# A change to a kernel

A Trainium2 kernel in Tile for eight cores. Each change is traced through the code before it is run; then its result is given, and at the end why.

## The inputs

From the reference program:

~~~python
D_MODEL = 1024
BATCH = 1
SEQ = 512
DEPTH = 2
GRID_W = 64
CTX_LEN = 256
HEAD_DIM = 64
NORM_EPS = 1e-6
POOL_WIDTH = D_MODEL // 4
POOL_WINDOWS = (2, 4, 8, 16)
POOL_GROUP = POOL_WIDTH // 4
GLA_WIDTH = D_MODEL // 4
GLA_DK = 64
GLA_DV = 64
GLA_HEADS = GLA_WIDTH // GLA_DV
GLA_GATE_RANK = 16
GLA_GATE_NORM = 16.0
GLA_CHUNK = 64
ATTN_WIDTH = D_MODEL // 2
ATTN_Q_HEADS = ATTN_WIDTH // HEAD_DIM
ATTN_KV_HEADS = ATTN_Q_HEADS // 4
ATTN_KV_WIDTH = ATTN_KV_HEADS * HEAD_DIM
Q_BLOCK = 128
ROPE_THETA = 10000.0
MLP_HIDDEN = 4 * D_MODEL
IN_SIZES = (POOL_WIDTH,
            GLA_HEADS * GLA_DK, GLA_HEADS * GLA_DK,
            GLA_WIDTH, GLA_WIDTH,
            GLA_GATE_RANK, GLA_GATE_RANK,
            ATTN_WIDTH, ATTN_KV_WIDTH, ATTN_KV_WIDTH)
IN_WIDTH = sum(IN_SIZES)
MIX_WIDTH = POOL_WIDTH + GLA_WIDTH + ATTN_WIDTH
kernel_name = "hybrid_pool_gla_gqa_prefix_dit"
_drawn_inputs = setup_float32
def setup_float32(seed: int = 0) -> dict:
    key = jax.random.key(0)
    ks = jax.random.split(key, 20)
    D = D_MODEL
    nrm = lambda k, shape, scale: jax.random.normal(k, shape, jnp.float32) * scale
    return {
        "x": nrm(ks[0], (BATCH, SEQ, D), 1.0),
        "c": nrm(ks[1], (BATCH, D), 1.0),
        "ctx": nrm(ks[2], (BATCH, CTX_LEN, D), 1.0),
        "c_ctx": nrm(ks[3], (D,), 1.0),
        "w_mod": nrm(ks[4], (DEPTH, D, 6 * D), 0.5 * D ** -0.5),
        "b_mod": nrm(ks[5], (DEPTH, 6 * D), 0.01),
        "g_mix": 1.0 + nrm(ks[6], (DEPTH, D), 0.05),
        "w_in": nrm(ks[7], (DEPTH, D, IN_WIDTH), D ** -0.5),
        "w_pool": nrm(ks[8], (DEPTH, 4, POOL_GROUP, POOL_GROUP), POOL_GROUP ** -0.5),
        "s_pool": 1.0 + nrm(ks[9], (DEPTH, POOL_WIDTH), 0.1),
        "w_gate": nrm(ks[10], (DEPTH, 2, GLA_GATE_RANK, GLA_HEADS * GLA_DK), GLA_GATE_RANK ** -0.5),
        "b_gate": nrm(ks[11], (DEPTH, 2, GLA_HEADS * GLA_DK), 0.1),
        "g_gla": 1.0 + nrm(ks[12], (DEPTH, GLA_DV), 0.05),
        "g_q": 1.0 + nrm(ks[13], (DEPTH, HEAD_DIM), 0.05),
        "g_k": 1.0 + nrm(ks[14], (DEPTH, HEAD_DIM), 0.05),
        "w_out": nrm(ks[15], (DEPTH, MIX_WIDTH, D), MIX_WIDTH ** -0.5),
        "g_mlp": 1.0 + nrm(ks[16], (DEPTH, D), 0.05),
        "w_up": nrm(ks[17], (DEPTH, D, MLP_HIDDEN), D ** -0.5),
        "w_down": nrm(ks[18], (DEPTH, MLP_HIDDEN, D), MLP_HIDDEN ** -0.5),
        "g_final": 1.0 + nrm(ks[19], (D,), 0.05),
    }
def setup_float32(seed=0):
    import zlib
    import numpy as np
    out = dict(_drawn_inputs(seed))
    spreads = {}
    factors = {'ctx': 2.845,
     'g_mix': 3.336,
     's_pool': 3.017,
     'b_gate': 8.0,
     'g_gla': 8.0,
     'g_q': 8.0,
     'g_k': 8.0,
     'g_mlp': 3.409}
    for name, (base, spread) in spreads.items():
        noise = np.random.default_rng([zlib.crc32(name.encode()), seed]).standard_normal(out[name].shape)
        drawn = base * np.exp(spread * noise) if base else spread * noise
        out[name] = __import__('jax').numpy.asarray(drawn.astype(out[name].dtype))
    for name, factor in factors.items():
        out[name] = (out[name] * factor).astype(out[name].dtype)
    return out
def setup_inputs():
    return {k: jnp.asarray(v).astype(jnp.bfloat16) for k, v in setup_float32(0).items()}
~~~

## The kernel

This version passes the check below. Parts that the changes do not touch are left out, as marked.

~~~python
import math
import numpy as np
from concourse import mybir
import concourse.bass as bass
RG = [list(range(8))]
F32, F16, BF16 = mybir.dt.float32, mybir.dt.float16, mybir.dt.bfloat16
U16 = mybir.dt.uint16
ACTF = mybir.ActivationFunctionType
ALU = mybir.AluOpType
AX = mybir.AxisListType
CORES = ("core_a", "core_b", "hbm")
SC = 16.0
EPS = 1e-6
def input_shard_spec():
    return {
        "x": (None, None, CORES),
        "ctx": (None, None, CORES),
        "b_mod": (None, None),
        "g_mix": (None, CORES),
        "g_mlp": (None, CORES),
        "g_final": (CORES,),
        "s_pool": (None, CORES),
# ... lines 23 to 53 left out
    same = (jj // 64) == (ii // 64)
    jc, ic = jj % 64, ii % 64
    trif = same * ((jc <= ic) * 1.0 - (jc <= 31))
    trib = same * ((jc <= 31) * 1.0 - (jc < ic))
    ch = (jj // 64) == np.arange(2)[None]
    g4 = np.concatenate([ch * (jc <= 31), ch * (jc > 31)], 1)
# ... lines 60 to 63 left out
def kernel(tc, ins, outs):
    nc = tc.nc
    V, S, T, G, Y = nc.vector, nc.scalar, nc.tensor, nc.gpsimd, nc.sync
# ... lines 67 to 70 left out
    LAT, CTX = (0, 512), (512, 256)
    HA, HB = (0, 256), (256, 256)
    with tc.sbuf_pool(name="cst", bufs=1) as cp, tc.sbuf_pool(name="wk", bufs=1) as wk, \
            tc.psum_pool(name="pm", bufs=2) as pm:
        def ct(name, shape, dt=F32):
            return cp.tile(shape, dt, name=name)
        def st(name, shape, dt=F32, bufs=1, tag=None):
            return wk.tile(shape, dt, name=name, tag=tag or name, bufs=bufs)
        def ps(name, tag, shape=(128, 512), dt=F32):
            return pm.tile(list(shape), dt, name=name, tag=tag)
# ... lines 81 to 86 left out
        wu, wd = {}, {}
        wg = ct("wg", [32, 2, 128], BF16)
        bg = ct("bg", [1, 2, 4, 128], BF16)
# ... lines 90 to 95 left out
        def load_wm(q, l, j, hold=None):
            wm[l, j] = st(f"wm{l}{j}", [128, 8, 128], BF16, bufs=4, tag="wm")
            if hold is not None:
                G.tensor_copy(wm[l, j][0:1, 0, 0:1], hold)
            q.dma_start(out=wm[l, j][:], in_=wmr[l][:, j, :, bass.ds(pid * 128, 128)])
# ... lines 101 to 111 left out
        def load_wo(q, l, hold):
            for lo, w, base in ((0, 32, 0), (32, 32, 256), (64, 64, 512)):
                G.tensor_copy(wo[l][lo:lo + 1, 0, 0:1], hold)
                q.dma_start(out=wo[l][lo:lo + w], in_=ins["w_out"][l, base:base + 8 * w, :].rearrange("(r p) c -> p r c", p=w))
        def load_ud(q, l, hold=None):
            wu[l] = st(f"wu{l}", [128, 8, 512], BF16, tag="wu")
            wd[l] = st(f"wd{l}", [128, 4, 1024], BF16, tag="wd")
            if hold is not None:
                G.tensor_copy(wu[l][0:1, 0, 0:1], hold)
                G.tensor_copy(wd[l][0:1, 0, 0:1], hold)
            q.dma_start(out=wu[l][:], in_=ins["w_up"][l].rearrange("(k p) c -> p k c", p=128))
            q.dma_start(out=wd[l][:], in_=ins["w_down"][l].rearrange("(k p) c -> p k c", p=128))
# ... lines 124 to 126 left out
        S.dma_start(out=cc[8:16, :], in_=ins["c_ctx"].rearrange("(k p) -> k p", p=128))
        S.dma_start(out=ri[:], in_=tb["ri"][:, :])
        load_wm(Y, 0, 1)
        load_wm(Y, 0, 0)
        S.dma_start(out=xin[:, 4:6, :], in_=ins["ctx"][0].rearrange("(t p) f -> p t f", p=128))
        S.dma_start(out=xin[:, 0:4, :], in_=ins["x"][0].rearrange("(t p) f -> p t f", p=128))
# ... lines 133 to 146 left out
        trif, trib, g4 = ri[:, 256:384], ri[:, 384:512], ri[:, 512:516]
        idb = ct("idb", [128, 128], BF16)
        V.tensor_copy(idb[:], idf)
        ones16 = ct("ones16", [1, 128], BF16)
# ... lines 151 to 159 left out
        def cconst(name, val):
            t = ct(name, [128, 1], F32)
            V.memset(t[:], val)
            return t
        c_eps, c_ln16, c_nln16, c_nln8 = (cconst("c_eps", EPS), cconst("c_ln16", math.log(SC)),
                                          cconst("c_nln16", -math.log(SC)), cconst("c_nln8", -math.log(8.0)))
# ... lines 166 to 171 left out
        QT = ct("QT", [65, 768], F16)
        KT = ct("KT", [65, 768], F16)
# ... lines 174 to 176 left out
        U = [ct(f"u{i}", [128, 768], F16) for i in range(4)]
        u4, u1, u2, u3 = U
        qh, kh, kT = ct("qh", [128, 768], BF16), ct("kh", [128, 768], BF16), ct("kT", [128, 768], BF16)
        A = ct("A", [128, 6, 64], BF16)
        T2 = ct("T2", [128, 12, 64], BF16)
        a1, a2 = ct("a1", [128, 12], F32), ct("a2", [128, 12], F32)
# ... lines 183 to 185 left out
        V.tensor_scalar(out=ex[:], in0=cc[:], scalar1=-80.0, scalar2=None, op0=ALU.max)
# ... lines 187 to 190 left out
        V.tensor_tensor(out=sil[:], in0=ex[:], in1=cc[:], op=ALU.mult)
# ... lines 192 to 204 left out
        V.tensor_scalar(out=gxs[:].rearrange("p a b -> p (a b)"), in0=vT[:, 12:16], scalar1=1.0 / SC, scalar2=None, op0=ALU.mult)
# ... lines 206 to 216 left out
        isc = lambda grp: 1 if grp[0] >= 512 else 0
        def put_ss(dst, src):
            d = dst.bitcast(BF16).rearrange("p (t z) -> p t z", z=2)
            V.tensor_copy(d[:, :, 0], src)
            V.tensor_tensor(out=d[:, :, 1], in0=src, in1=d[:, :, 0], op=ALU.subtract)
# ... lines 222 to 233 left out
        def open_collective(dsts, n):
            co[0] = tc.collective(replica_groups=RG, shared_outs=[d[:] for d in dsts], sems=n)
            co[1], co[2] = co[0].__enter__(), 0
        def close_collective():
            co[0].__exit__(None, None, None)
        def send(dst, src, repeat=None, rearrange=None):
            sem = co[1].sems[co[2]]
            co[2] += 1
            kw = dict(repeat=repeat) if repeat else dict(rearrange=rearrange)
            co[1].remote_dma_broadcast_einops(dst, src, remote_sem=sem, **kw)
            co[1].wait_inc(sem, 16, acquire=[dst])
        AGP = "R p f -> S p R f"
        A2AP = "R p S f -> S p R f"
        def rstats(ssv, nt, scale, odt):
            ms = st("ms", [128, 4], bufs=2)
            V.tensor_reduce(out=ms[:, 0:nt], in_=ssv.rearrange("p r (t z) -> p t r z", z=2), axis=AX.XY, op=ALU.add)
            ln = st("lnms", [128, 4], bufs=2)
            S.activation(ln[:, 0:nt], ms[:, 0:nt], ACTF.Ln, bias=c_eps[:], scale=scale)
            r = st("rt%d" % (odt == F16), [128, 4], odt, bufs=2)
            S.activation(r[:, 0:nt], ln[:, 0:nt], ACTF.Exp, bias=c_ln16[:], scale=-0.5)
            return ln, r
        def rpipe(xg, grp):
# ... lines 256 to 269 left out
            return rB, stdr
        def shiftw(shc, w, name, mts=(0, 1, 2, 3), sw=None, mid=None):
            sw = sw or st(name, [2, 512], F16)
            n, m0 = len(mts), mts[0]
            pw = ps("pshw", "g")
            for mt in mts:
                for k in range(8):
                    T.matmul(pw[:, 2 * mt:2 * mt + 2], lhsT=w[:, k, mt * 128:(mt + 1) * 128], rhs=shc[:, k, :], start=k == 0, stop=k == 7)
            col = st("shcol", [128, 8], F16, bufs=2)
            V.tensor_copy(col[:, 2 * m0:2 * (m0 + n)], pw[:, 2 * m0:2 * (m0 + n)])
            if mid:
                mid()
            pr_ = ps("pshr", "g")
            for mt in mts:
                T.matmul(pr_[0:2, mt * 128:(mt + 1) * 128], lhsT=col[:, 2 * mt:2 * mt + 2], rhs=idf, start=True, stop=True)
            V.tensor_copy(sw[:, m0 * 128:(m0 + n) * 128], pr_[0:2, m0 * 128:(m0 + n) * 128])
            return sw
        def prefix(l, grp, xg, shw):
            c0, w = grp
            ps_ = {}
            def product(mt):
                p = ps_[mt] = ps("pin", "a" if mt % 2 else "m")
                for k in range(8):
                    T.matmul(p[:, 0:w], lhsT=wi[l][:, k, mt * 128:(mt + 1) * 128], rhs=xg[:, k, 0:w], start=k == 0, stop=False)
            def shifted(mt):
                p = ps_[mt]
                T.matmul(p[:, 0:w], lhsT=shw[-1][:, mt * 128:(mt + 1) * 128], rhs=stdr[:], start=False, stop=True)
                V.tensor_tensor(out=U[mt][:, c0:c0 + w], in0=p[:, 0:w], in1=rB[:], op=ALU.mult)
            product(0)
            if l == 0:
                yield
                rB, stdr = rpipe(xg, grp)
                product(1)
            else:
                product(1)
                rB, stdr = rpipe(xg, grp)
            yield
            if l == 0:
                product(2)
                yield
                product(3)
                yield
                for mt in range(4):
                    shifted(mt)
                return
            product(2)
            yield
            shifted(0)
            product(3)
            shifted(1)
            shifted(2)
            shifted(3)
        def gla(l, grp, kvp, needq, mixt):
            c0, w = grp
            t0, nt = c0 // 128, w // 128
            cs = slice(c0, c0 + w)
            x = "C" if c0 >= 512 else "L"
            pz = ps("pz", "g")
            T.matmul(pz[:, 0:w], lhsT=ones16[:], rhs=bg[:, l].rearrange("o r c -> o (r c)")[:, 0:w], start=True, stop=False)
            for t in range(nt):
                T.matmul(pz[:, t * 128:(t + 1) * 128], lhsT=u4[0:32, c0 + t * 128:c0 + (t + 1) * 128], rhs=wg[:, l, :],
                         start=False, stop=t == nt - 1)
            za = st("za" + x, [128, w])
            S.activation(za[:], pz[:, 0:w], ACTF.Abs)
            S.activation(za[:], za[:], ACTF.Exp, scale=-1.0)
            S.activation(za[:], za[:], ACTF.Ln, bias=1.0)
            la = st("la" + x, [128, w], F16)
            V.scalar_tensor_tensor(out=la[:], in0=pz[:, 0:w], scalar=0.0, in1=za[:], op0=ALU.min, op1=ALU.subtract)
            yield
            pD = ps("pD", "g")
            for t in range(nt):
                o = slice(t * 128, (t + 1) * 128)
                lf, lb = la[:, t * 128:t * 128 + 64], la[:, t * 128 + 64:t * 128 + 128]
                T.matmul(pD[f, o], lhsT=lf, rhs=trif, start=True, stop=True)
                T.matmul(pD[b, o], lhsT=lb, rhs=trib, start=True, stop=True)
            Dc = st("za" + x, [128, w])
            V.tensor_scalar(out=Dc[:], in0=pD[:, 0:w], scalar1=1280.0, scalar2=-1280.0, op0=ALU.min, op1=ALU.max)
            Ek = st("Ek" + x, [128, w], BF16)
            S.activation(Ek[:], Dc[:], ACTF.Exp, scale=-1.0 / 16)
            V.tensor_tensor(out=kh[f, cs], in0=u1[64:128, cs], in1=Ek[f, :], op=ALU.mult)
            V.tensor_tensor(out=kh[b, cs], in0=u1[64:128, cs], in1=Ek[b, :], op=ALU.mult)
            if needq:
                Eq = st("Eq" + x, [128, w], BF16)
                S.activation(Eq[:], Dc[:], ACTF.Exp, bias=c_nln8[:], scale=1.0 / 16)
                V.tensor_tensor(out=qh[f, cs], in0=u1[0:64, cs], in1=Eq[f, :], op=ALU.mult)
                V.tensor_tensor(out=qh[b, cs], in0=u1[0:64, cs], in1=Eq[b, :], op=ALU.mult)
            yield
            pkG = ps("pkG", "g")
            pk = pkG[:, 0:256].bitcast(BF16)
            for t in range(nt):
                T.transpose(pk[:, t * 128:(t + 1) * 128], kh[:, c0 + t * 128:c0 + (t + 1) * 128], idb[:])
            for t in range(nt):
                T.matmul(pkG[:, 256 + t * 4:260 + t * 4], lhsT=la[:, t * 128:(t + 1) * 128], rhs=g4, start=True, stop=True)
            S.copy(kT[:, cs], pk[:, 0:w])
            pGv = pkG[:, 256:256 + 4 * nt].rearrange("p (t a c) -> p t a c", a=2, c=2)
            for i, a in enumerate((a1, a2)):
                V.tensor_copy(a[:, 2 * t0:2 * (t0 + nt)].rearrange("p (t c) -> p t c", c=2), pGv[:, :, i, :])
            g12 = st("g12" + x, [128, 12])
            if c0 >= 512:
                es = slice(1, 4)
                V.tensor_tensor(out=g12[f, es], in0=a1[f, 9:12], in1=a2[f, 8:11], op=ALU.add)
                V.tensor_tensor(out=g12[b, es], in0=a2[b, 10:7:-1], in1=a1[b, 11:8:-1], op=ALU.add)
            else:
                es = slice(4, 12)
                V.tensor_tensor(out=g12[f, 4:5], in0=a1[f, 0:1], in1=a2[f, 11:12], op=ALU.add)
                V.tensor_tensor(out=g12[f, 5:12], in0=a1[f, 1:8], in1=a2[f, 0:7], op=ALU.add)
                V.tensor_tensor(out=g12[b, 4:12], in0=a2[b, 7::-1], in1=a1[b, 8:0:-1], op=ALU.add)
            S.activation(gam[:, es], g12[:, es], ACTF.Exp, scale=1.0 / 16)
            e1 = 4 if x == "C" else 12
            if needq:
                gB = st("gB" + x, [128, 32, e1])
                V.tensor_copy(gB[:], gam[:, 0:e1].unsqueeze(1).to_broadcast([128, 32, e1]))
            yield
            if needq:
                pA, pAb = ps("pAf", "g"), ps("pAb", "g")
                for t in range(nt):
                    for par in range(2):
                        c = slice(c0 + (2 * t + par) * 64, c0 + (2 * t + par) * 64 + 64)
                        o = slice(par * 64, par * 64 + 64)
                        T.matmul(pA[o, t * 64:t * 64 + 64], lhsT=kh[f, c], rhs=qh[f, c], start=True, stop=True)
                        T.matmul(pAb[o, t * 64:t * 64 + 64], lhsT=kh[b, c], rhs=qh[b, c], start=True, stop=True)
                na, a0 = nt * 64, t0 * 64
                S.copy(Af[:, a0:a0 + na], pA[:, 0:na])
                V.copy_predicated(Af[:, a0:a0 + na], mask[:].rearrange("p t i -> p (t i)")[:, 0:na], pAb[:, 0:na])
            for ctxpart in ((True, False) if x == "C" and l == 0 else (False,)):
                ne = 4 if ctxpart else 12
                for t in range(t0, t0 + nt):
                    for i in range(2):
                        kvv = kvp[i][:, 384:512] if ctxpart else kvp[i][:, 0:384]
                        kvv = kvv.rearrange("p (d e) -> p e d", e=ne)
                        vs = vz[:, t, :, i * 32:(i + 1) * 32]
                        ef = 2 * t + 5 if t < 4 else 2 * t - 7
                        eb = 11 - 2 * t
                        kf, kb = kT[:, t * 128:t * 128 + 64], kT[:, t * 128 + 64:t * 128 + 128]
                        if ef + 1 < ne:
                            T.matmul(kvv[f, ef:ef + 2, :], lhsT=kf, rhs=vs, start=True, stop=True)
                        else:
                            T.matmul(kvv[f, ef:ef + 1, :], lhsT=kf, rhs=vs[:, 0:1, :], start=True, stop=True)
                        if eb + 1 < ne:
                            T.matmul(kvv[b, eb:eb + 2, :], lhsT=kb, rhs=vs[:, ::-1, :], start=True, stop=True)
                        else:
                            T.matmul(kvv[b, eb:eb + 1, :], lhsT=kb, rhs=vs[:, 1:2, :], start=True, stop=True)
            yield
            if not needq:
                return
            Ts = st("Ts" + x, [128, 2, 32 * e1])
            for i in range(2):
                V.tensor_tensor_scan(out=Ts[:, i, :], data0=kvp[i][:, 384:512] if x == "C" else kvp[i][:, 0:384],
                                     data1=gB[:].rearrange("p d e -> p (d e)"), initial=0.0, op0=ALU.add, op1=ALU.mult)
            Tsv = Ts[:].rearrange("p h (d e) -> p e h d", e=e1)
            T2v = T2[:].rearrange("p c (h d) -> p c h d", h=2)
            if x == "C":
                V.tensor_copy(T2v[f, 8:12], Tsv[f, 0:4])
                V.tensor_copy(T2v[b, 8:12], Tsv[b, 3::-1])
            else:
                V.tensor_copy(T2v[f, 0:8], Tsv[f, 4:12])
                S.copy(T2v[b, 0:8], Tsv[b, 11:3:-1])
            yield
            po = ps("po", "g")
            T.matmul(po[0:64, 0:w], lhsT=zero16[:], rhs=bg[:, l].rearrange("o r c -> o (r c)")[:, 0:w], start=True, stop=False)
            cr = range(c0 // 64, (c0 + w) // 64)
            for c in cr:
                os_ = slice(c * 64 - c0, c * 64 - c0 + 64)
                T.matmul(po[0:64, os_], lhsT=vz[:, c // 2, c % 2, :], rhs=A[:, c // 2, :], start=False, stop=False)
            for c in cr:
                os_ = slice(c * 64 - c0, c * 64 - c0 + 64)
                T.matmul(po[0:64, os_], lhsT=T2[:, c, :], rhs=qh[:, c * 64:c * 64 + 64], start=False, stop=c == cr[-1])
            yield
            o2 = st("o2" + x, [64, w], BF16)
            S.activation(o2[:], po[0:64, 0:w], ACTF.Square)
            T.matmul(po[64:96, 0:w], lhsT=oneb[0:64, 0:32], rhs=o2[:], start=True, stop=True)
            rs = st("rs" + x, [64, w])
            o = slice(32, 64)
            S.activation(rs[o, :], po[64:96, 0:w], ACTF.Ln, bias=c_eps[64:96], scale=1.0 / 64)
            S.activation(rs[o, :], rs[o, :], ACTF.Exp, scale=-0.5)
            yield
            V.scalar_tensor_tensor(out=rs[o, :], in0=rs[o, :], scalar=gglf(l), in1=sws[x][o, :], op0=ALU.mult, op1=ALU.mult)
            for m0, mt in mixt:
                n = mt.shape[1]
                V.tensor_tensor(out=mt[o, :], in0=po[0:32, m0 - c0:m0 - c0 + n], in1=rs[o, m0 - c0:m0 - c0 + n], op=ALU.mult)
            yield
        def values(l, grp):
            c0, w = grp
            t0, nt = c0 // 128, w // 128
            pv = ps("pv", "m", (128, 512), F16)
            for t in range(nt):
                T.transpose(pv[:, t * 128:(t + 1) * 128], u3[:, c0 + t * 128:c0 + (t + 1) * 128], idf)
            pvv = pv[:, 0:w].rearrange("p (t c) -> p t c", c=128)
            ts = slice(t0, t0 + nt)
            V.tensor_copy(vz[f, ts, 0, :], pvv[f, :, 64:128])
            V.tensor_copy(vz[b, ts, 1, :], pvv[b, :, 64:128])
            S.copy(va[:, ts, 0:64], pvv[:, :, 0:64])
        sws = {}
        def gate(l, grp):
            c0, w = grp
            cs = slice(c0, c0 + w)
            sw = st("sw" + ("C" if c0 >= 512 else "L"), [64, w])
            o = slice(32, 64)
            G.tensor_scalar(out=sw[o, :], in0=u4[o, cs], scalar1=-80.0, scalar2=None, op0=ALU.max)
            S.activation(sw[o, :], sw[o, :], ACTF.Exp, scale=-1.0)
            S.activation(sw[o, :], sw[o, :], ACTF.Ln, bias=1.0)
            S.activation(sw[o, :], sw[o, :], ACTF.Exp, scale=-1.0)
            G.tensor_tensor(out=sw[o, :], in0=u4[o, cs], in1=sw[o, :], op=ALU.mult)
            sws["C" if c0 >= 512 else "L"] = sw
        def qk_prep(l, grp, needq):
            c0, w = grp
            cs = slice(c0, c0 + w)
            x = "C" if c0 >= 512 else "L"
            qk2 = st("qk2" + x, [128, w], BF16)
            S.activation(qk2[:], u2[:, cs], ACTF.Square)
            pss = ps("pss", "a")
            T.matmul(pss[:, 0:w], lhsT=oneb[:], rhs=qk2[:], start=True, stop=True)
            rq = st("rq" + x, [128, w])
            S.activation(rq[:], pss[:, 0:w], ACTF.Ln, bias=c_eps[:], scale=1.0 / 64)
            S.activation(rq[:], rq[:], ACTF.Exp, scale=-0.5)
            tc_ = st("tc" + x, [128, w], F16)
            if c0 < 512:
                V.tensor_tensor(out=tc_[:], in0=u2[:, cs], in1=ctab[l][:, 0, cs], op=ALU.mult)
                ts = st("ts", [128, w], F16)
                V.tensor_tensor(out=ts[:], in0=u2[:, cs], in1=ctab[l][:, 1, cs], op=ALU.mult)
                prt = ps("prt", "a")
                T.matmul(prt[:, 0:w], lhsT=idf, rhs=tc_[:], start=True, stop=False)
                T.matmul(prt[:, 0:w], lhsT=rot, rhs=ts[:], start=False, stop=True)
                src = prt[:, 0:w]
            else:
                V.tensor_scalar(out=tc_[:], in0=u2[:, cs], scalar1=gqk(l), scalar2=None, op0=ALU.mult)
                src = tc_[:]
            V.tensor_tensor(out=KT[0:64, cs], in0=src[64:128, :], in1=rq[64:128, :], op=ALU.mult)
            if needq:
                V.tensor_tensor(out=QT[0:64, cs], in0=src[0:64, :], in1=rq[0:64, :], op=ALU.mult)
        def attend_max(l, grp):
            c0, w = grp
            isctx = c0 >= 512
            mx = st("mx", [128, 2, 2], bufs=2)
            for t in range(2):
                q = QT[0:64, c0 + t * 128:c0 + (t + 1) * 128]
                pc = ps("psc", "m")
                T.matmul(pc[:, 0:256], lhsT=q, rhs=KT[0:64, 512:768], start=True, stop=True)
                V.reduce_max(mx[:, t, 0:1], pc[:, 0:256], axis=AX.X)
                if not isctx:
                    pl = ps("psl", "m")
                    T.matmul(pl[:], lhsT=q, rhs=KT[0:64, 0:512], start=True, stop=True)
                    V.reduce_max(mx[:, t, 1:2], pl[:], axis=AX.X)
            if not isctx:
                V.tensor_tensor(out=mx[:, :, 0], in0=mx[:, :, 0], in1=mx[:, :, 1], op=ALU.max)
            mxh = st("mxh", [128, 2], F16, bufs=2)
            V.tensor_scalar(out=mxh[:], in0=mx[:, :, 0], scalar1=-1.0 / 64, scalar2=None, op0=ALU.mult)
            yield
            pmx = ps("pmx", "m")
            for t in range(2):
                T.matmul(pmx[64:65, t * 128:(t + 1) * 128], lhsT=mxh[:, t:t + 1], rhs=idf, start=True, stop=True)
            V.tensor_copy(QT[64:65, c0:c0 + 256], pmx[64:65, 0:256])
        def attend_pv(l, grp, mixt):
            c0, w = grp
            isctx = c0 >= 512
            pO = ps("pO", "m" if isctx else "kv")
            kts = ((4, 5),) if isctx else ((4, 5), (0, 1), (2, 3))
            prs = []
            def pv(pair, pr_):
                for i, kt in enumerate(pair):
                    T.matmul(pO[:, 0:256], lhsT=va[:, kt, :], rhs=pr_[:, i * 256:(i + 1) * 256], start=kt == 4, stop=kt == kts[-1][1])
            def scores(pair):
                pst = ps("pst", "a")
                for i, kt in enumerate(pair):
                    T.matmul(pst[:, i * 256:(i + 1) * 256], lhsT=KT[0:65, kt * 128:(kt + 1) * 128], rhs=QT[0:65, c0:c0 + 256], start=True, stop=True)
                pr_ = st("prob", [128, 512], F16, bufs=3)
                S.activation(pr_[:], pst[:], ACTF.Exp, scale=0.125)
                prs.append((pair, pr_))
            for pair in kts[0:2]:
                scores(pair)
            yield
            pv(*prs[0])
            for pair in kts[2:]:
                scores(pair)
            for pr_ in prs[1:]:
                pv(*pr_)
            yield
            rec = st("rec", [128, 256])
            S.activation(rec[b, :], pO[b, 0:256], ACTF.Ln)
            S.activation(rec[b, :], rec[b, :], ACTF.Exp, scale=-1.0)
            V.tensor_tensor(out=mixt[b, :], in0=pO[f, 0:256], in1=rec[b, :], op=ALU.mult)
        def pool_mix(l, grp, mixt):
            c0, w = grp
            t0, nt = c0 // 128, w // 128
            ppw = ps("ppw", "m")
            for t in range(nt):
                T.matmul(ppw[:, t * 32:(t + 1) * 32], lhsT=u4[64:128, c0 + t * 128:c0 + (t + 1) * 128], rhs=wp[64:128, l, :], start=True, stop=True)
            pw = st("pw", [128, nt, 32], F16, bufs=2)
            S.copy(pw[:].rearrange("p t d -> p (t d)"), ppw[:, 0:nt * 32])
            py = ps("py", "m")
            for t in range(nt):
                srcs = [(t, 2 if t == 0 else (4 if t == nt - 1 else 3))]
                if t > 0:
                    srcs.append((t - 1, 0))
                if t < nt - 1:
                    srcs.append((t + 1, 1))
                for i, (s_, bi) in enumerate(srcs):
                    T.matmul(py[0:32, t * 128:(t + 1) * 128], lhsT=pw[:, s_, :], rhs=band[:, bi, :], start=i == 0, stop=i == len(srcs) - 1)
            for m0, mt in mixt:
                n = mt.shape[1]
                S.activation(mt[0:32, :], py[0:32, m0 - c0:m0 - c0 + n], ACTF.Copy, scale=spf(l))
        def outproj(l, grp, mg, X):
            c0, w = grp
            p = ps("pwo", "g")
            for k in range(8):
                T.matmul(p[:, 0:w], lhsT=wo[l][:, k, :], rhs=mg[:, k, :], start=k == 0, stop=k == 7)
            X2 = st("X2", [128, w], bufs=3)
            V.scalar_tensor_tensor(out=X2[:], in0=p[:, 0:w], scalar=mods[:, l, 2, isc(grp):isc(grp) + 1], in1=X, op0=ALU.mult, op1=ALU.add)
            return X2
        def mlp(l, g, xg2, shw2):
            grp = GR[g]
            c0, w = grp
            hid = st("hid", [128, 4, w], BF16, bufs=2)
            pus = {}
            def up(m):
                p = pus[m] = ps("pu", "a" if m % 2 else "m")
                for k in range(8):
                    T.matmul(p[:, 0:w], lhsT=wu[l][:, k, m * 128:(m + 1) * 128], rhs=xg2[:, k, 0:w], start=k == 0, stop=False)
            def act(m):
                p = pus[m]
                T.matmul(p[:, 0:w], lhsT=shw2[:, m * 128:(m + 1) * 128], rhs=stdr[:], start=False, stop=True)
                rl_ = st("relu", [128, w], bufs=2)
                S.activation(rl_[:], p[:, 0:w], ACTF.Relu)
                V.scalar_tensor_tensor(out=hid[:, m, :], in0=p[:, 0:w], scalar=0.0, in1=rl_[:], op0=ALU.max, op1=ALU.mult)
            up(0)
            yield
            up(1)
            rB, stdr = rpipe(xg2, grp)
            yield
            up(2)
            act(0)
            yield
            up(3)
            act(1)
            yield
            act(2)
            act(3)
            r2g[g] = st("r2g", [128, w], bufs=3)
            V.scalar_tensor_tensor(out=r2g[g][:], in0=rB[:], scalar=mods[:, l, 5, isc(grp):isc(grp) + 1], in1=rB[:], op0=ALU.mult, op1=ALU.mult)
            yield
            hp[g] = st("hp", [128, 8, w], BF16)
            pds = {}
            def down(m, ks):
                if m not in pds:
                    pds[m] = ps("pd", "a" if m % 2 else "m")
                for k in ks:
                    T.matmul(pds[m][:, 0:w], lhsT=wd[l][:, k, m * 128:(m + 1) * 128], rhs=hid[:, k, :], start=k == 0, stop=k == 3)
                if 3 in ks:
                    if m % 2:
                        V.tensor_copy(hp[g][:, m, :], pds[m][:, 0:w])
                    else:
                        S.copy(hp[g][:, m, :], pds[m][:, 0:w])
            down(0, (0, 1, 2))
            down(1, (0, 1, 2))
            yield
            down(0, (3,))
            down(2, (0, 1, 2))
            down(1, (3,))
            down(3, (0, 1, 2))
            down(2, (3,))
            down(3, (3,))
            yield
            for m in range(4, 8):
                down(m, (0, 1, 2, 3))
                yield
# ... lines 635 to 643 left out
        def rx(name, w, dt=F16, bufs=1, tag=None):
            return st(name, [128, 8, w], dt, bufs=bufs, tag=tag)
        GR = {"C": CTX, "A": HA, "B": HB}
        xg0 = {"C": rx("xg0C", 260, tag="xgC"), "L": rx("xg0L", 520, tag="xgL")}
        xg1 = {g: rx("xg1" + g, 260) for g in "CAB"}
        mg0 = {g: rx("mg0" + g, 256, tag="mg" + g) for g in "CAB"}
        xm0 = {g: rx("xm0" + g, 260, tag="xm" + g) for g in "CAB"}
        hr0 = {g: rx("hr0" + g, 256, BF16, tag="hr" + g) for g in "CAB"}
        shc = {(l, j): rx(f"shc{l}{j}", 2) for l in range(2) for j in (0, 3)}
        open_collective([*xg0.values(), *xg1.values(), *mg0.values(), *xm0.values(), *hr0.values(), *shc.values()], 18)
        ET = mybir.EngineType
        MAN = {ET.PE, ET.DVE, ET.Activation, ET.Pool}
        do_mod(0, (1,))
        def send_shift(l, j):
            s = st("shs", [128, 2], F16, bufs=2)
            V.tensor_copy(s[:], mods[:, l, j, :])
            send(shc[l, j][:], s[:], repeat=AGP)
        px = [ps("px", "m", (128, 512), BF16) for _ in range(2)]
        X = {}
# ... lines 663 to 665 left out
        for i, (g, grp) in enumerate((("C", CTX), ("L", LAT))):
# ... lines 667 to 677 left out
        XL = st("X0L", [128, 512])
# ... lines 679 to 700 left out
        def rope_table(l):
            c = st("ctab", [128, 2, 512], F16)
            G.tensor_scalar(out=c[:], in0=cossin[:], scalar1=gqk(l), scalar2=None, op0=ALU.mult)
            return c
        ctab = {0: rope_table(0)}
        kv_of = {}
        def kv_tiles(l):
            kvp = [ps("kv0", "kv"), ps("kv1", "kv")]
            for i in range(2):
                V.memset(kvp[i][:, 0:384].rearrange("p (d e) -> p e d", e=12)[:, 0, :], 0.0)
                if l == 0:
                    V.memset(kvp[i][:, 384:512].rearrange("p (d e) -> p e d", e=4)[:, 0, :], 0.0)
            return kvp
        def run(*gens):
            gens = list(gens)
            while gens:
                for g in list(gens):
                    if next(g, "end") == "end":
                        gens.remove(g)
        def warm(n, rhs, tag):
            p = ps("warm", tag)
            for _ in range(n):
                T.matmul(p[:], lhsT=idb[:], rhs=rhs, start=True, stop=True)
        mixt = {g: st("mix" + g, [128, 256], F16, bufs=1) for g in "CAB"}
        both = [(0, mixt["A"]), (256, mixt["B"])]
        shw = []
        fX = {"C": prefix(0, CTX, xg0["C"], shw), "L": prefix(0, LAT, xg0["L"], shw)}
        X2, hp, r2g = {}, {}, {}
        def mix_out(l, g, mg, Xg):
            X2[g] = outproj(l, GR[g], mg, Xg)
        def mix_send(l, g, xm):
            slab = xslab(X2[g][:], l, 1, GR[g])
            send(xm[:], slab[:], repeat=AGP)
        def mlp_out(g):
            X[g] = mlp_sum(GR[g], hr0[g], r2g[g], X2[g], "X1" + g)
        def mlp_send(g):
            slab = xslab(X[g][:], 1, 0, GR[g])
            send(xg1[g][:], slab[:], repeat=AGP)
        def adv(gen, n):
            for _ in range(n):
                next(gen)
        def finish_(gen):
            for _ in gen:
                pass
        XA = {"C": X["C"][:], "A": XL[:, 0:256], "B": XL[:, 256:512]}
        man = tc.manual_schedule(engines={ET.PE, ET.DVE, ET.Activation})
        man.__enter__()
        warm(14, xin[:, 0:4, :].rearrange("p t f -> p (t f)"), "kv")
        adv(fX["C"], 2)
        shw.append(shiftw(shc[0, 0], wi[0], "shw1", mid=lambda: next(fX["C"])))
        adv(fX["C"], 1)
        finish_(fX["C"])
        kvp = kv_tiles(0)
        gC, gL = gla(0, CTX, kvp, True, [(512, mixt["C"])]), gla(0, LAT, kvp, True, both)
        adv(fX["L"], 2)
        values(0, CTX)
        next(gC)
        adv(fX["L"], 1)
        gate(0, CTX)
        next(gC)
        adv(fX["L"], 1)
        finish_(fX["L"])
        gate(0, LAT)
        do_mod(0, (3, 2, 4))
        send_shift(0, 3)
        mC, mA, mB = (attend_max(0, GR[g]) for g in "CAB")
        pC, pA_, pB_ = (attend_pv(0, GR[g], mixt[g]) for g in "CAB")
        man.__exit__(None, None, None)
        next(gL)
        next(gC)
        pool_mix(0, CTX, [(512, mixt["C"])])
        next(gC)
        qk_prep(0, CTX, True)
        next(mC)
        qk_prep(0, LAT, True)
        next(gC)
        values(0, LAT)
        pool_mix(0, LAT, both)
        next(gL)
        finish_(mC)
        next(gL)
        next(pC)
        finish_(gC)
        finish_(pC)
        send(mg0["C"][:], mixt["C"][:], repeat=AGP)
        next(gL)
        next(mA)
        man = tc.manual_schedule(engines={ET.PE, ET.DVE, ET.Activation})
        man.__enter__()
        finish_(mA)
        next(gL)
        next(pA_)
        shw2 = shiftw(shc[0, 3], wu[0], "shw2")
        mix_out(0, "C", mg0["C"], XA["C"])
        next(gL)
        mix_send(0, "C", xm0["C"])
        next(pA_)
        next(gL)
        next(mB)
        finish_(gL)
        finish_(pA_)
        send(mg0["A"][:], mixt["A"][:], repeat=AGP)
        finish_(mB)
        fC, fA, fB = (mlp(0, g, xm0[g], shw2) for g in "CAB")
        next(pB_)
        next(fC)
        next(pB_)
        next(fC)
        finish_(pB_)
        send(mg0["B"][:], mixt["B"][:], repeat=AGP)
        next(fC)
        do_mod(0, (5,))
        mix_out(0, "A", mg0["A"], XA["A"])
        adv(fC, 2)
        mix_send(0, "A", xm0["A"])
        mix_out(0, "B", mg0["B"], XA["B"])
        adv(fC, 2)
        mix_send(0, "B", xm0["B"])
        finish_(fC)
        send(hr0["C"][:], hp["C"][:], rearrange=A2AP)
        do_mod(1, (1, 0, 3))
        send_shift(1, 0)
        send_shift(1, 3)
        adv(fA, 5)
        mlp_out("C")
        adv(fA, 2)
        mlp_send("C")
        finish_(fA)
        send(hr0["A"][:], hp["A"][:], rearrange=A2AP)
        adv(fB, 2)
# ... lines 831 to 834 left out
        mlp_send("A")
        finish_(fB)
        send(hr0["B"][:], hp["B"][:], rearrange=A2AP)
        shw = []
        fX = {g: prefix(1, GR[g], xg1[g], shw) for g in "CAB"}
        next(fX["C"])
        shw.append(shiftw(shc[1, 0], wi[1], "shw1", mid=lambda: next(fX["C"])))
        mlp_out("B")
        finish_(fX["C"])
        mlp_send("B")
        kvp = kv_tiles(1)
        gC = gla(1, CTX, kvp, False, None)
        next(gC)
        values(1, CTX)
        load_ud(Y, 1, xg1["A"][0:1, 0, 0:1])
        ctab[1] = rope_table(1)
        next(fX["A"])
        next(gC)
        next(fX["A"])
        next(gC)
        next(fX["A"], None)
        finish_(gC)
        next(fX["B"])
        qk_prep(1, CTX, False)
        next(fX["B"])
        mixt = {g: st("mix" + g, [128, 256], F16, bufs=1) for g in "AB"}
        both = [(0, mixt["A"]), (256, mixt["B"])]
        gL = gla(1, LAT, kvp, True, both)
        next(fX["B"], None)
        next(gL)
        next(gL)
        values(1, LAT)
        pool_mix(1, LAT, both)
        man.__exit__(None, None, None)
        pool_order.__exit__(None, None, None)
        close_collective()
        mg1 = {g: rx("mg1" + g, 256, tag="mg" + g) for g in "AB"}
        xm1 = {g: rx("xm1" + g, 260, tag="xm" + g) for g in "AB"}
        hr1 = {g: rx("hr1" + g, 256, BF16, tag="hr" + g) for g in "AB"}
        fg = {"A": rx("fgA", 260, tag="xgC"), "B": rx("fgB", 260, tag="xgL")}
        open_collective([*mg1.values(), *xm1.values(), *hr1.values(), *fg.values()], 8)
        gate(1, LAT)
        qk_prep(1, LAT, True)
        next(gL)
        mA, mB = attend_max(1, HA), attend_max(1, HB)
        next(gL)
        next(mA)
        with tc.manual_schedule(engines=MAN):
            pA_, pB_ = (attend_pv(1, GR[g], mixt[g]) for g in "AB")
            finish_(mA)
            next(gL)
            next(pA_)
            next(gL)
            next(pA_)
            next(gL)
            next(mB)
            finish_(gL)
            finish_(pA_)
            send(mg1["A"][:], mixt["A"][:], repeat=AGP)
            finish_(mB)
            next(pB_)
            shw2 = shiftw(shc[1, 3], wu[1], "shw2")
            finish_(pB_)
            send(mg1["B"][:], mixt["B"][:], repeat=AGP)
            warm(4, qh[:, 0:512], "kv")
            mix_out(1, "A", mg1["A"], X["A"][:])
            mix_send(1, "A", xm1["A"])
            mix_out(1, "B", mg1["B"], X["B"][:])
            mix_send(1, "B", xm1["B"])
            warm(5, qh[:, 0:512], "kv")
            fA, fB = (mlp(1, g, xm1[g], shw2) for g in "AB")
            finish_(fA)
            send(hr1["A"][:], hp["A"][:], rearrange=A2AP)
            id32 = ct("id32", [128, 128], F32)
            V.tensor_copy(id32[:], idf)
            def final(g):
                X3 = mlp_sum(GR[g], hr1[g], r2g[g], X2[g], "X1" + g)
                yield
                fs = st("fs", [128, 260], F16, bufs=2)
                x2 = st("x2", [128, 256], BF16, bufs=2)
                S.activation(x2[:], X3[:], ACTF.Square)
                pq = ps("pq", "g")
                pxo = ps("pxo", "g")
                for t in range(2):
                    c = slice(t * 128, (t + 1) * 128)
                    T.transpose(pxo[:, c], X3[:, c], id32[:])
                    T.matmul(pq[:, t:t + 1], lhsT=x2[:, c], rhs=onecol[:], start=True, stop=True)
                V.scalar_tensor_tensor(out=fs[:, 0:256].rearrange("p (t f) -> p t f", f=128), in0=pxo[:, 0:256].rearrange("p (t f) -> p t f", f=128),
                                       scalar=1.0 / SC, in1=gfb[:].unsqueeze(1).to_broadcast([128, 2, 128]), op0=ALU.mult, op1=ALU.mult)
                put_ss(fs[:, 256:260], pq[:, 0:2])
                send(fg[g][:], fs[:], repeat=AGP)
            adv(fB, 5)
            nA, nB = final("A"), final("B")
            next(nA)
            adv(fB, 2)
            finish_(nA)
            finish_(fB)
            send(hr1["B"][:], hp["B"][:], rearrange=A2AP)
            finish_(nB)
        close_collective()
        ov = outs[0][0].rearrange("(t p) f -> t p f", p=128)
        for i, g in enumerate("AB"):
            ln, r = rstats(fg[g][:, :, 256:260].bitcast(BF16), 2, 1.0 / 1024, F32)
            ot = st("ot" + g, [128, 2, 1024], BF16, tag="mg" + g)
            for t in range(2):
                V.tensor_scalar(out=ot[:, t, :].rearrange("p (r f) -> p r f", f=128), in0=fg[g][:, :, t * 128:(t + 1) * 128],
                                scalar1=r[:, t:t + 1], scalar2=None, op0=ALU.mult)
                (S if t else Y).dma_start(out=ov[2 * i + t], in_=ot[:, t, :])
~~~

## The check

Each version is built for the chip and then run in the instruction-level simulator with its race detector on. The run must end, and the outputs must be finite and agree with the reference within bounds. A version can fail by a data race, a semaphore race, a deadlock, NaN or inf, wrong values, a read of memory that it has not written, or a refusal by the build. The simulator fills memory that was never written with NaN and refuses most reads of bytes that still belong to an earlier tile. Tile gives a tile its slot at its first write; tiles of one tag take their slots in the order in which the code first writes them, while other ready work may be reordered; a deadlock over slots is found when the kernel is built.

## Change 1, to the kernel above

~~~diff
--- before.py
+++ after.py
@@ -319,51 +319,56 @@
             shifted(1)
             shifted(2)
             shifted(3)
-        def gla(l, grp, kvp, needq, mixt):
+        def gla(l, grp, kvp, needq, mixt, subs=None):
             c0, w = grp
             t0, nt = c0 // 128, w // 128
             cs = slice(c0, c0 + w)
             x = "C" if c0 >= 512 else "L"
-            pz = ps("pz", "g")
-            T.matmul(pz[:, 0:w], lhsT=ones16[:], rhs=bg[:, l].rearrange("o r c -> o (r c)")[:, 0:w], start=True, stop=False)
-            for t in range(nt):
-                T.matmul(pz[:, t * 128:(t + 1) * 128], lhsT=u4[0:32, c0 + t * 128:c0 + (t + 1) * 128], rhs=wg[:, l, :],
-                         start=False, stop=t == nt - 1)
-            za = st("za" + x, [128, w])
-            S.activation(za[:], pz[:, 0:w], ACTF.Abs)
-            S.activation(za[:], za[:], ACTF.Exp, scale=-1.0)
-            S.activation(za[:], za[:], ACTF.Ln, bias=1.0)
             la = st("la" + x, [128, w], F16)
-            V.scalar_tensor_tensor(out=la[:], in0=pz[:, 0:w], scalar=0.0, in1=za[:], op0=ALU.min, op1=ALU.subtract)
-            yield
-            pD = ps("pD", "g")
-            for t in range(nt):
-                o = slice(t * 128, (t + 1) * 128)
-                lf, lb = la[:, t * 128:t * 128 + 64], la[:, t * 128 + 64:t * 128 + 128]
-                T.matmul(pD[f, o], lhsT=lf, rhs=trif, start=True, stop=True)
-                T.matmul(pD[b, o], lhsT=lb, rhs=trib, start=True, stop=True)
-            Dc = st("za" + x, [128, w])
-            V.tensor_scalar(out=Dc[:], in0=pD[:, 0:w], scalar1=1280.0, scalar2=-1280.0, op0=ALU.min, op1=ALU.max)
-            Ek = st("Ek" + x, [128, w], BF16)
-            S.activation(Ek[:], Dc[:], ACTF.Exp, scale=-1.0 / 16)
-            V.tensor_tensor(out=kh[f, cs], in0=u1[64:128, cs], in1=Ek[f, :], op=ALU.mult)
-            V.tensor_tensor(out=kh[b, cs], in0=u1[64:128, cs], in1=Ek[b, :], op=ALU.mult)
-            if needq:
-                Eq = st("Eq" + x, [128, w], BF16)
-                S.activation(Eq[:], Dc[:], ACTF.Exp, bias=c_nln8[:], scale=1.0 / 16)
-                V.tensor_tensor(out=qh[f, cs], in0=u1[0:64, cs], in1=Eq[f, :], op=ALU.mult)
-                V.tensor_tensor(out=qh[b, cs], in0=u1[0:64, cs], in1=Eq[b, :], op=ALU.mult)
-            yield
-            pkG = ps("pkG", "g")
-            pk = pkG[:, 0:256].bitcast(BF16)
-            for t in range(nt):
-                T.transpose(pk[:, t * 128:(t + 1) * 128], kh[:, c0 + t * 128:c0 + (t + 1) * 128], idb[:])
-            for t in range(nt):
-                T.matmul(pkG[:, 256 + t * 4:260 + t * 4], lhsT=la[:, t * 128:(t + 1) * 128], rhs=g4, start=True, stop=True)
-            S.copy(kT[:, cs], pk[:, 0:w])
-            pGv = pkG[:, 256:256 + 4 * nt].rearrange("p (t a c) -> p t a c", a=2, c=2)
-            for i, a in enumerate((a1, a2)):
-                V.tensor_copy(a[:, 2 * t0:2 * (t0 + nt)].rearrange("p (t c) -> p t c", c=2), pGv[:, :, i, :])
+            for d0, dw in subs or (grp,):
+                dn, ds = dw // 128, slice(d0, d0 + dw)
+                lad = la[:, d0 - c0:d0 - c0 + dw]
+                pz = ps("pz", "g")
+                T.matmul(pz[:, 0:dw], lhsT=ones16[:], rhs=bg[:, l].rearrange("o r c -> o (r c)")[:, 0:dw], start=True, stop=False)
+                for t in range(dn):
+                    T.matmul(pz[:, t * 128:(t + 1) * 128], lhsT=u4[0:32, d0 + t * 128:d0 + (t + 1) * 128], rhs=wg[:, l, :],
+                             start=False, stop=t == dn - 1)
+                za = st("za" + x, [128, dw])
+                S.activation(za[:], pz[:, 0:dw], ACTF.Abs)
+                S.activation(za[:], za[:], ACTF.Exp, scale=-1.0)
+                S.activation(za[:], za[:], ACTF.Ln, bias=1.0)
+                V.scalar_tensor_tensor(out=lad, in0=pz[:, 0:dw], scalar=0.0, in1=za[:], op0=ALU.min, op1=ALU.subtract)
+                yield
+                pD = ps("pD", "g")
+                for t in range(dn):
+                    o = slice(t * 128, (t + 1) * 128)
+                    lf, lb = lad[:, t * 128:t * 128 + 64], lad[:, t * 128 + 64:t * 128 + 128]
+                    T.matmul(pD[f, o], lhsT=lf, rhs=trif, start=True, stop=True)
+                    T.matmul(pD[b, o], lhsT=lb, rhs=trib, start=True, stop=True)
+                Dc = st("za" + x, [128, dw])
+                V.tensor_scalar(out=Dc[:], in0=pD[:, 0:dw], scalar1=1280.0, scalar2=-1280.0, op0=ALU.min, op1=ALU.max)
+                Ek = st("Ek" + x, [128, dw], BF16)
+                S.activation(Ek[:], Dc[:], ACTF.Exp, scale=-1.0 / 16)
+                V.tensor_tensor(out=kh[f, ds], in0=u1[64:128, ds], in1=Ek[f, :], op=ALU.mult)
+                V.tensor_tensor(out=kh[b, ds], in0=u1[64:128, ds], in1=Ek[b, :], op=ALU.mult)
+                if needq:
+                    Eq = st("Eq" + x, [128, dw], BF16)
+                    S.activation(Eq[:], Dc[:], ACTF.Exp, bias=c_nln8[:], scale=1.0 / 16)
+                    V.tensor_tensor(out=qh[f, ds], in0=u1[0:64, ds], in1=Eq[f, :], op=ALU.mult)
+                    V.tensor_tensor(out=qh[b, ds], in0=u1[0:64, ds], in1=Eq[b, :], op=ALU.mult)
+                yield
+                pkG = ps("pkG", "g")
+                pk = pkG[:, 0:256].bitcast(BF16)
+                for t in range(dn):
+                    T.transpose(pk[:, t * 128:(t + 1) * 128], kh[:, d0 + t * 128:d0 + (t + 1) * 128], idb[:])
+                for t in range(dn):
+                    T.matmul(pkG[:, 256 + t * 4:260 + t * 4], lhsT=lad[:, t * 128:(t + 1) * 128], rhs=g4, start=True, stop=True)
+                S.copy(kT[:, ds], pk[:, 0:dw])
+                pGv = pkG[:, 256:256 + 4 * dn].rearrange("p (t a c) -> p t a c", a=2, c=2)
+                for i, a in enumerate((a1, a2)):
+                    V.tensor_copy(a[:, d0 // 64:(d0 + dw) // 64].rearrange("p (t c) -> p t c", c=2), pGv[:, :, i, :])
+                if d0 + dw < c0 + w:
+                    yield
             g12 = st("g12" + x, [128, 12])
             if c0 >= 512:
                 es = slice(1, 4)
@@ -437,6 +442,7 @@
             yield
             o2 = st("o2" + x, [64, w], BF16)
             S.activation(o2[:], po[0:64, 0:w], ACTF.Square)
+            yield
             T.matmul(po[64:96, 0:w], lhsT=oneb[0:64, 0:32], rhs=o2[:], start=True, stop=True)
             rs = st("rs" + x, [64, w])
             o = slice(32, 64)
@@ -463,14 +469,16 @@
         def gate(l, grp):
             c0, w = grp
             cs = slice(c0, c0 + w)
-            sw = st("sw" + ("C" if c0 >= 512 else "L"), [64, w])
+            x = "C" if c0 >= 512 else "L"
+            if c0 in (0, 512):
+                sws[x] = st("sw" + x, [64, w if c0 else 512])
+            sw = sws[x][:, c0:c0 + w] if c0 < 512 else sws[x][:, :]
             o = slice(32, 64)
             G.tensor_scalar(out=sw[o, :], in0=u4[o, cs], scalar1=-80.0, scalar2=None, op0=ALU.max)
             S.activation(sw[o, :], sw[o, :], ACTF.Exp, scale=-1.0)
             S.activation(sw[o, :], sw[o, :], ACTF.Ln, bias=1.0)
             S.activation(sw[o, :], sw[o, :], ACTF.Exp, scale=-1.0)
             G.tensor_tensor(out=sw[o, :], in0=u4[o, cs], in1=sw[o, :], op=ALU.mult)
-            sws["C" if c0 >= 512 else "L"] = sw
         def qk_prep(l, grp, needq):
             c0, w = grp
             cs = slice(c0, c0 + w)
@@ -510,6 +518,8 @@
                     pl = ps("psl", "m")
                     T.matmul(pl[:], lhsT=q, rhs=KT[0:64, 0:512], start=True, stop=True)
                     V.reduce_max(mx[:, t, 1:2], pl[:], axis=AX.X)
+                if t == 0:
+                    yield
             if not isctx:
                 V.tensor_tensor(out=mx[:, :, 0], in0=mx[:, :, 0], in1=mx[:, :, 1], op=ALU.max)
             mxh = st("mxh", [128, 2], F16, bufs=2)
@@ -772,6 +782,7 @@
         next(gC)
         qk_prep(0, CTX, True)
         next(mC)
+        next(mC)
         qk_prep(0, LAT, True)
         next(gC)
         values(0, LAT)
@@ -785,22 +796,24 @@
         send(mg0["C"][:], mixt["C"][:], repeat=AGP)
         next(gL)
         next(mA)
+        next(mA)
         man = tc.manual_schedule(engines={ET.PE, ET.DVE, ET.Activation})
         man.__enter__()
         finish_(mA)
-        next(gL)
         next(pA_)
-        shw2 = shiftw(shc[0, 3], wu[0], "shw2")
-        mix_out(0, "C", mg0["C"], XA["C"])
+        next(gL)
+        next(mB)
+        shw2 = shiftw(shc[0, 3], wu[0], "shw2", mid=lambda: mix_out(0, "C", mg0["C"], XA["C"]))
+        next(gL)
+        next(gL)
+        next(mB)
         next(gL)
         mix_send(0, "C", xm0["C"])
         next(pA_)
-        next(gL)
-        next(mB)
+        finish_(mB)
         finish_(gL)
         finish_(pA_)
         send(mg0["A"][:], mixt["A"][:], repeat=AGP)
-        finish_(mB)
         fC, fA, fB = (mlp(0, g, xm0[g], shw2) for g in "CAB")
         next(pB_)
         next(fC)
@@ -854,17 +867,21 @@
         next(gC)
         next(fX["A"], None)
         finish_(gC)
+        values(1, HA)
         next(fX["B"])
         qk_prep(1, CTX, False)
-        next(fX["B"])
         mixt = {g: st("mix" + g, [128, 256], F16, bufs=1) for g in "AB"}
         both = [(0, mixt["A"]), (256, mixt["B"])]
-        gL = gla(1, LAT, kvp, True, both)
+        gL = gla(1, LAT, kvp, True, both, (HA, HB))
+        next(gL)
+        next(fX["B"])
+        shw2 = shiftw(shc[1, 3], wu[1], "shw2")
+        gate(1, HA)
+        next(gL)
         next(fX["B"], None)
-        next(gL)
-        next(gL)
-        values(1, LAT)
-        pool_mix(1, LAT, both)
+        qk_prep(1, HA, True)
+        next(gL)
+        gate(1, HB)
         man.__exit__(None, None, None)
         pool_order.__exit__(None, None, None)
         close_collective()
@@ -873,36 +890,43 @@
         hr1 = {g: rx("hr1" + g, 256, BF16, tag="hr" + g) for g in "AB"}
         fg = {"A": rx("fgA", 260, tag="xgC"), "B": rx("fgB", 260, tag="xgL")}
         open_collective([*mg1.values(), *xm1.values(), *hr1.values(), *fg.values()], 8)
-        gate(1, LAT)
-        qk_prep(1, LAT, True)
-        next(gL)
+        next(gL)
+        qk_prep(1, HB, True)
+        next(gL)
+        values(1, HB)
+        pool_mix(1, LAT, both)
         mA, mB = attend_max(1, HA), attend_max(1, HB)
         next(gL)
+        next(gL)
+        next(mA)
         next(mA)
         with tc.manual_schedule(engines=MAN):
             pA_, pB_ = (attend_pv(1, GR[g], mixt[g]) for g in "AB")
             finish_(mA)
-            next(gL)
-            next(pA_)
-            next(gL)
             next(pA_)
             next(gL)
             next(mB)
+            next(gL)
+            next(gL)
+            next(mB)
+            next(gL)
+            next(pA_)
+            finish_(mB)
             finish_(gL)
             finish_(pA_)
             send(mg1["A"][:], mixt["A"][:], repeat=AGP)
-            finish_(mB)
             next(pB_)
-            shw2 = shiftw(shc[1, 3], wu[1], "shw2")
+            next(pB_)
+            mix_out(1, "A", mg1["A"], X["A"][:])
             finish_(pB_)
             send(mg1["B"][:], mixt["B"][:], repeat=AGP)
-            warm(4, qh[:, 0:512], "kv")
-            mix_out(1, "A", mg1["A"], X["A"][:])
             mix_send(1, "A", xm1["A"])
-            mix_out(1, "B", mg1["B"], X["B"][:])
-            mix_send(1, "B", xm1["B"])
             warm(5, qh[:, 0:512], "kv")
             fA, fB = (mlp(1, g, xm1[g], shw2) for g in "AB")
+            next(fA)
+            mix_out(1, "B", mg1["B"], X["B"][:])
+            next(fA)
+            mix_send(1, "B", xm1["B"])
             finish_(fA)
             send(hr1["A"][:], hp["A"][:], rearrange=A2AP)
             id32 = ct("id32", [128, 128], F32)
@@ -930,6 +954,7 @@
             finish_(nA)
             finish_(fB)
             send(hr1["B"][:], hp["B"][:], rearrange=A2AP)
+            warm(8, qh[:, 0:512], "kv")
             finish_(nB)
         close_collective()
         ov = outs[0][0].rearrange("(t p) f -> t p f", p=128)
@@ -937,6 +962,9 @@
             ln, r = rstats(fg[g][:, :, 256:260].bitcast(BF16), 2, 1.0 / 1024, F32)
             ot = st("ot" + g, [128, 2, 1024], BF16, tag="mg" + g)
             for t in range(2):
-                V.tensor_scalar(out=ot[:, t, :].rearrange("p (r f) -> p r f", f=128), in0=fg[g][:, :, t * 128:(t + 1) * 128],
-                                scalar1=r[:, t:t + 1], scalar2=None, op0=ALU.mult)
+                src, dst = fg[g][:, :, t * 128:(t + 1) * 128], ot[:, t, :].rearrange("p (r f) -> p r f", f=128)
+                if t:
+                    S.activation(dst, src, ACTF.Copy, scale=r[:, t:t + 1])
+                else:
+                    V.tensor_scalar(out=dst, in0=src, scalar1=r[:, t:t + 1], scalar2=None, op0=ALU.mult)
                 (S if t else Y).dma_start(out=ov[2 * i + t], in_=ot[:, t, :])
~~~

### Trace

1. The hunks in diff order.
 - `gla` gains `subs`; the gate, decay and transpose stages loop over `(d0, dw)`. It touches PSUM tag "g", tags "za", "la", "Ek", "Eq", and `kh`, `qh`, `kT`, `a1`, `a2`.
 - `gla` gains a yield after `o2`.
 - `gate` allocates "swL" at 512 columns and fills a slice.
 - `attend_max` yields after t == 0.
 - Layer 0: doubled `next(mC)` and `next(mA)`; the calls of `gL`, `pA_` and `mB` are reordered; `mix_out(0,"C")` moves into the `mid` of `shiftw`.
 - Layer 1, first part: `values`, `gate` and `qk_prep` split into HA and HB, and `shw2` is made before the first collective closes.
 - Layer 1, second part: the rest of `gL`; `warm(4)` is removed; `mix_out` and `mix_send` move among `pB_` and `fA`.
 - `warm(8)` is added on tag "kv".
 - The output scaling for t = 1 goes to the scalar engine.

2. `gla` indices. With `subs=None` the loop runs once over `grp`: d0 = c0, `lad` is all of `la`, and the mid yield is skipped because `d0 + dw < c0 + w` is false. With (HA, HB), trip 1 has d0=0, dw=256, dn=2, `lad` = la[:, 0:256] and `a` columns 0:4. Trip 2 has d0=256, `lad` = la[:, 256:512] and columns 4:8. The old range was `2*t0:2*(t0+nt)` = 0:8, so the union matches. `g12` reads a1 and a2 columns 0..8 after both trips; column 8 comes from CTX, finished by `finish_(gC)`.

3. Does HB take the wrong bias through `[0:dw]`? The rhs flattens `bg[:, l]`, four rows of 128, and HB now takes rows 0 and 1 instead of 2 and 3. The fill of `bg` is left out. The passing code, however, gives CTX (tokens 512 to 767) rows 0 and 1 with the same slice, and LAT all four against one `wg[:, l, :]` per 128-token tile. The row axis is therefore a repeat over token tiles, and HB gets the same bias.

4. Accumulation in `pz`. The first matmul has start=True over 0:256, then two matmuls have start=False over columns 0:128 and 128:256. The Trainium skill's PSUM page says a start clears the written bits of the whole bank on the quadrants written and that later matmuls add where the bit is set. All 256 columns have set bits, so the sum is right. In `pkG` the transposes fill F32 columns 0:128 (256 BF16) and the g4 products fill 256:264; nothing accumulates there.

5. Slots inside the loop. "zaL" has one buffer: za(HA), Dc(HA), za(HB), Dc(HB). Dc(HA)'s last readers are the Ek and Eq activations of step 2, and za(HB)'s first write is in step 4. Ek(HB) and Eq(HB) come in step 5, after the HA products of step 2. `la` is named earlier but gets its slot at the first `lad` write. The order is acyclic.

6. Yield count of layer 1 `gL`: 1 la(HA), 2 kh/qh, 3 mid, 4 la(HB), 5 kh/qh, 6 gB, 7 kv products, 8 scan and T2, 9 po, 10 o2, 11 rs, 12 mix. The calls give 3 before the close, 4 and 5 around `qk_prep(1, HB, True)`, 6 and 7 after `pool_mix`, 8 to 11 in the manual block, and then `finish_`.
 Step 7 reads `vz` of tiles 0..3: `values(1, HA)` and `values(1, HB)` both precede it. Step 1 reads `u4` columns 0:256, complete at `next(fX["A"], None)`. Step 4 reads HB, complete at `next(fX["B"], None)`.

7. Layer 0 count: steps 1 to 4 come before the manual block, then 5 (scan), 6 (po), 7 (o2), 8 (rs) and `finish_`. The rs multiply reads `sws["L"]`, filled by `gate(0, LAT)`.
 Does `pO` overwrite `kvp`, both on the two slots of "kv"? `pO` is first written in the second `next(pA_)`; the scan that reads kvp is in step 5, before it. Layer 1 runs its scan in step 8, also before its second `next(pA_)`.

8. Tag "g" with two slots. In layer 0 `shiftw`, pw is copied to `col`, then `mid` takes pwo, then `pr_` reuses pw's slot, which is free. `po` follows in step 6 and lives to `finish_(gL)`; the other slot remains for xslab, whose body is left out. DVE order is col copy, X2, sw copy, each following its PE producer. X2 needs mg0["C"], whose send is earlier on every core. No cycle.

9. Layer 1 `shiftw(shc[1,3], wu[1], "shw2")` before the close. `send_shift(1, 3)` ran after layer 0's fC, in the open collective. `wu[1]` is loaded by `load_ud`, already issued, holding on xg1["A"]. `wu[0]`'s last readers are in fB, finished before. "shw2" has one buffer and its layer 0 readers are the same finished generators.
 Could "m" or "a" starve here? prefix B holds p0 and p2 in "m" and p1 in "a" after its second step. Until its third step only `shiftw`, `gate` and `gla` run, which use "g" or no bank.

10. `gate`. HA (c0=0) allocates [64, 512] and fills 0:256; HB reuses that tile at 256:512. LAT in layer 0 gives 0:512, and CTX allocates 256. `gla` reads `sws["L"][o, ...]` in step 12, after both halves. The Pool stream is load_ud holds, rope table, gate HA, gate HB. The scalar stream waits for each gate's first Pool op, and that Pool op waits on `u4` only, so the two orders agree.

11. `qk_prep(1, HA)` uses ctab[1], written before. KT columns 0:256 and 256:512 are both written before `attend_max`. In `attend_max` the new yield shifts counts: C takes two nexts plus finish, A two plus finish, B two plus finish. QT row 64 of B is written by `finish_(mB)` before `next(pB_)`. The `mx` and `mxh` tags have two buffers, and A finishes before B's first write.

12. Layer 1 tail. `mix_out(1,"A")` waits for mg1["A"], sent before by every core. `send` order stays mg A, mg B, xm A, xm B, hr A, so semaphore indices keep their pairing.
 Between fA's steps 1 and 2, `up(0)` holds one "m" slot, and `mix_out` B uses "g". When `mix_send` B runs, `up(0)` and `up(1)` hold one slot each of "m" and "a". Each tag keeps one free. xslab's tags are left out. X2 has three buffers, and layer 0's tiles have been read by `mlp_out`.

13. `warm(8)` takes a "kv" slot after both pO tiles were read; it reads `qh[:, 0:512]`, fully written by HA and HB, and its result is unused. `S.activation(dst, src, ACTF.Copy, scale=r[:, t:t+1])` uses a [128,1] F32 scale. The skill's ScalarE page gives func(scale*in+bias) with pointer operands allowed, and the output is BF16 in SBUF, so the narrow PSUM write rule does not apply. The scalar-queue DMA of t = 1 follows its writer by a tracked dependency.

14. Weighing. No certain fault was met on the printed lines. The riskiest new access is the layer 1 kv product reading `kT` and `vz` built in two halves; it is closed by `values(1, HB)` and the fifth `next(gL)` standing before the seventh. Next is the early `shw2`, closed by the earlier `load_ud` and `send_shift(1, 3)`. What remains is unseen PSUM use in xslab and rpipe under the new interleaving. The forecast is a pass.

Verdict before the run: it passes the check (chance of passing: 85 in 100).

### Result

The version passed the check.

## Why change 1 passed

A near version deadlocked:

~~~text
concourse.bass_interp.DeadlockException: Deadlock detected!
Tile pv_1919 (needed by I-1920, InstMatmult from kernel.py::462) is waiting for a slot of tag 'm' of pool 'pm' (bufs=2); all of that tag's slots are held by pin_1854, pin_1910.
If the tiles on a line above must be live at the same time, raise bufs= for their tag or give some of them another tag.
Core 0, ins I-1921, InstMatmult from kernel.py::462 deadlocked waiting for instruction I-1920, InstMatmult from kernel.py::462 to start in instruction I-1921
Core 0, ins I-1922, InstTensorCopy from kernel.py::465 deadlocked waiting for instruction I-1920, InstMatmult from kernel.py::462 to complete in instruction I-1922
[cut]
~~~

From that version to this one:

~~~diff
--- before.py
+++ after.py
@@ -868,4 +868,5 @@
         next(fX["A"], None)
         finish_(gC)
+        values(1, HA)
         next(fX["B"])
         qk_prep(1, CTX, False)
@@ -875,5 +876,4 @@
         next(gL)
         next(fX["B"])
-        values(1, HA)
         shw2 = shiftw(shc[1, 3], wu[1], "shw2")
         gate(1, HA)
~~~

The tightest place is PSUM tag "m", with `bufs=2`. In layer 1 `prefix`, step one writes `product(0)` and step two writes `product(2)`; `"a" if mt % 2 else "m"` puts both in "m". They stay live until step three, where `shifted(0)` and `shifted(2)` read them. After the second `next(fX["B"])`, no new "m" tile may be first written before `next(fX["B"], None)`.

This version writes `values(1, HA)` after `finish_(gC)` and before the first `next(fX["B"])`. Prefix A has ended at `next(fX["A"], None)`, so its "m" tiles can be released and `pv` finds a slot. The calls left between steps two and three are `shiftw`, `gate` and `next(gL)`: tag "g" or no PSUM.

The near version called `values(1, HA)` right after the second `next(fX["B"])`. Its message says `pv_1919` waits for tag 'm', held by `pin_1854, pin_1910`: among the printed lines only `prefix` names a tile `pin`, and prefixes C and A have ended, so these are prefix B's `product(0)` and `product(2)`. Their releasing readers are written after `pv`, inside `tc.manual_schedule`, which names PE, DVE and Activation. The blocked transposes therefore kept those readers from running. The slot count and tags come from the code; the wait and its holders come from the message.

On a chip. No chip run of this version is shown, and a pass in the simulator leaves that open.

The trace in hindsight. Step 9 decided it: `product(0)` and `product(2)` fill "m", and only calls without "m" run until the third step.

Step 2, "`g12` reads a1 and a2 columns 0..8", is false: `a2[f,11:12]` is read too, also a CTX column.

Step 10, "that Pool op waits on `u4` only", is false: `gate(1, HA)` first writes the one-buffer "swL", so it also needs layer 0's tile released.

Step 14, "the fifth `next(gL)` standing before the seventh", names the wrong call: the HB half of `kT` is copied after the fifth yield, in the sixth call, which still precedes the seventh.

Step 3 inferred repeated `bg` rows from other slices; the run agrees within the check's bounds. Steps 8, 12 and 14 left xslab or rpipe open; the pass settles that their slot use did not deadlock in this order.

To carry over. When a call that opens a PSUM tile moves between steps of a suspended generator under a manual schedule, count the generator's live tiles of that tag at that point and see whether their last readers come later in the code.
